# A change to a kernel

A Trainium2 kernel in Tile. Each change is traced through the code before it is run; then its result is given, and at the end why.

## The inputs

From the reference program:

~~~python
D_MODEL = 1024
BATCH = 1
SEQ = 1024
DEPTH = 1
CHUNK = 64
D_INNER = 2 * D_MODEL
SSD_HEAD_DIM = 64
SSD_HEADS = D_INNER // SSD_HEAD_DIM
SSD_GROUPS = 8
SSD_STATE = 128
SSD_CONV = 4
SSD_CONV_DIM = D_INNER + 2 * SSD_GROUPS * SSD_STATE
CONF_DIM = D_MODEL
CONF_KERNEL = 31
PEER_HEADS = 8
PEER_N_KEYS = 128
PEER_EXPERTS = PEER_N_KEYS * PEER_N_KEYS
PEER_TOPK = 16
PEER_KEY_DIM = 256
PEER_HALF = PEER_KEY_DIM // 2
PEER_TOKEN_BLOCK = 128
PLE_DIM = 256
COL_Z = D_INNER
COL_XBC = COL_Z + SSD_CONV_DIM
COL_DT = COL_XBC + SSD_HEADS
COL_GLU = COL_DT + 2 * CONF_DIM
COL_GA = COL_GLU + D_MODEL
IN_COLS = COL_GA + D_MODEL
EPS = 1e-6
kernel_name = "hybrid_ssd_conformer_peer_block"
_first_inputs = setup_inputs
_narrow_inputs = setup_inputs
~~~

The reference program's inputs, by name, type and shape:

~~~text
x: float32 [1, 1024, 1024]
p: float32 [1, 1, 1024, 256]
norm_mix_w: float32 [1, 1024]
w_in: float32 [1, 1024, 10272]
conv_ssd_w: float32 [1, 4, 4096]
conv_ssd_b: float32 [1, 4096]
dt_bias: float32 [1, 32]
a_log: float32 [1, 32]
d_skip: float32 [1, 32]
ssd_norm_w: float32 [1, 2048]
w_ssd_out: float32 [1, 2048, 1024]
conv_dw_w: float32 [1, 31, 1024]
conv_dw_b: float32 [1, 1024]
conv_ln_w: float32 [1, 1024]
conv_ln_b: float32 [1, 1024]
w_conv_out: float32 [1, 1024, 1024]
b_conv_out: float32 [1, 1024]
w_o: float32 [1, 1024, 1024]
norm_ffn_w: float32 [1, 1024]
peer_wq: float32 [1, 1024, 2048]
peer_keys: float32 [1, 8, 2, 128, 128]
peer_u: float32 [1, 16384, 1024]
peer_v: float32 [1, 16384, 1024]
norm_ple_w: float32 [1, 1024]
w_ple_gate: float32 [1, 1024, 1024]
w_ple_proj: float32 [1, 256, 1024]
final_norm_w: float32 [1024]
~~~

## The kernel

This version passes the check below. Parts that the changes do not touch are left out, as marked.

~~~python
from collections import deque
from contextlib import ExitStack, nullcontext
import concourse.bass as bass
import concourse.tile as tile
from concourse import mybir
F32 = mybir.dt.float32
F32R = mybir.dt.float32r
BF16 = mybir.dt.bfloat16
I32 = mybir.dt.int32
U32 = mybir.dt.uint32
AF = mybir.ActivationFunctionType
OP = mybir.AluOpType
AX = mybir.AxisListType
PSUM = bass.MemoryType.PSUM
DRAM = bass.MemoryType.DRAM
D = 1024
KT = D // 128
S = 1024
TH = 512
NB = TH // 128
HB = NB // 2
Q = TH // 2
NG = 8
NE = 16384
EB = NE // 128
EPS = 1e-6
GB = 32
PCOL = {}
_n = 0
for _name, _w in (("nm", 8), ("cw", 128), ("cb", 32), ("sn", 16), ("dw", 248), ("db", 8), ("lw", 8),
                  ("lb", 8), ("bo", 8), ("nf", 8), ("np", 8), ("fn", 8)):
    PCOL[_name] = (_n, _w)
    _n += _w
NPAR = _n
class K:
    def part0(k, tc):
        h = 0
        with tc.tile_pool(name="mid", bufs=1) as k.scope:
            k.hn = k.norm_in(0)
            k.norm_in(1)
            k.mix(h)
    def mix(k, h):
        k.stage(f"glu{h}")
        k.glu_in(h)
        k.stage(f"gates{h}")
        k.ssd_dt(h)
        for i in range(16):
            k.gates_in(h, i)
        k.stage(f"ssd{h}")
        for g in range(NG):
            k.ssd_group(h, g)
            if g == 5:
                k.flush(k.cq)
                k.conformer_mid(h)
        k.ssd_tail()
        if h == 0:
            k.zero_gates(15, k.m)
        k.stage(f"merge{h}")
        k.merge(h)
    def __init__(self, ctx, nc, tc, I, out):
        self.nc, self.tc, self.I, self.out = nc, tc, I, out
        self.sb = ctx.enter_context(tc.tile_pool(name="sb", bufs=1))
        self.ps = ctx.enter_context(tc.tile_pool(name="ps", bufs=1, space=PSUM))
        self.dr = ctx.enter_context(tc.tile_pool(name="dr", bufs=1, space=DRAM))
        self.scope = self.gp = None
        self.b1 = {"A": 13, "F": 9, "U": 9, "cu": 1, "ca": 1}
        self.b3 = {"F": 6, "G": 2}
        self.b4 = {"F": 4, "G": 2, "A": 17}
        self.bufs = self.b1
        self.taps = 0
        self.xeact = False
        self.rawb, self.hlb, self.xkb, self.pb = 3, 3, 9, (3, 3)
        self.chain = (1, 2)
        self.E0, self.G, self.G4, self.vb, self.psb = 48, 2, 4, 4, 4
        self.order = (1, 0)
        self.cq, self.gq, self.sq = deque(), deque(), deque()
        self.cc = self.gc = self.cr = self.gr = 0.0
        self.sr = 0.5
        self.Y = []
        self.m = None
        self.tl = 0
        self.vc = 2.0
        self.sc = 0.0
        self.rates = dict(glu0=(4.0, 0), gates0=(4.0, 0), ssd0=(1.0, 0), merge0=(0, 0), choose0=(0, 0),
                          glu1=(2.0, 3.0), gates1=(2.0, 4.0), ssd1=(0.5, 3.0), merge1=(0, 4.0), choose1=(0, 3.0),
                          up=(0, 4.0), down=(0, 3.0))
        self.sr, self.vc, self.E0 = 1.0, 4.0, 112
    @staticmethod
    def run(q, credit):
        while q and credit > 0:
            try:
                credit -= next(q[0])
            except StopIteration:
                q.popleft()
        return min(credit, 0.0) if q else 0.0
    def tick(self, anchor):
        with self.tc.issue_after(anchor.ins):
            self.cc = self.run(self.cq, self.cc + self.cr)
            self.gc = self.run(self.gq, self.gc + self.gr)
    def flush(self, q):
        self.run(q, 1e9)
    def stage(self, name):
        self.cr, self.gr = self.rates[name]
    def A(self, shape, dtype=F32, tag="A", pool=None):
        t = (pool or self.scope).tile([128, 544 if tag == "cu" else 516], F32, name=tag, tag=tag, bufs=self.bufs[tag])
        n = 1
        for s in shape[1:]:
            n *= s
        v = t[:shape[0], :n]
        if len(shape) == 3:
            v = v.rearrange("p (a b) -> p a b", b=shape[2])
        elif len(shape) == 4:
            v = v.rearrange("p (a b c) -> p a b c", b=shape[2], c=shape[3])
        return v if dtype == F32 else v.bitcast(dtype)
    def rowx(self):
        return self.sb.tile([128, 2, 512], F32R, name="row", tag="row", bufs=8)
    def row(self):
        return self.sb.tile([128, 1024], F32, name="row", tag="row", bufs=8)
    def mmp(self):
        return self.ps.tile([128, 512], F32, name="mm", tag="mm", bufs=self.pb[0])
    def sp(self):
        return self.ps.tile([128, 512], F32, name="sp", tag="sp", bufs=self.pb[1])
    def par(self, name, i, j=None):
        c = PCOL[name][0] + i
        return self.prm[:, c:c + 1]
    def weight(self, src, tag="hl", bufs=None, pool=None):
        nc = self.nc
        raw = self.sb.tile([128, 1024], F32, name="raw", tag="raw", bufs=self.rawb)
        nc.sync.dma_start(raw, src)
        hl = (pool or self.sb).tile([128, 2, 8, 128], F32R, name=tag, tag=tag, bufs=bufs or self.hlb)
        h = hl[:, 0].rearrange("p k c -> p (k c)")
        l = hl[:, 1].rearrange("p k c -> p (k c)")
        nc.scalar.activation(h, raw, AF.Copy)
        self.tick(nc.vector.tensor_tensor(l, raw, h.bitcast(F32), op=OP.subtract))
        return hl
    def split(self, src, t=None):
        if t is None:
            t = self.sb.tile([128, 2, 512], F32R, name="xk", tag="xk", bufs=self.xkb)
        self.nc.scalar.activation(t[:, 0], src, AF.Copy)
        self.nc.vector.tensor_tensor(t[:, 1], src, t[:, 0].bitcast(F32), op=OP.subtract)
        return t
    def mm3(self, ps, w, xs, start=True, stop=True):
        mm = self.nc.tensor.matmul
        n = len(xs)
        for k, x in enumerate(xs):
            mm(ps, w[k][0], x[:, 0], start=start and k == 0, stop=False)
            mm(ps, w[k][0], x[:, 1], start=False, stop=False)
        for k, x in enumerate(xs):
            mm(ps, w[k][1], x[:, 0], start=False, stop=stop and k == n - 1)
    @staticmethod
    def wk(hl, ks=range(8)):
        return [(hl[:, 0, k, :], hl[:, 1, k, :]) for k in ks]
    def rstd(self, sq_tiles, n, eps):
        nc = self.nc
        p = self.sp()
        for k, q in enumerate(sq_tiles):
            nc.tensor.matmul(p, self.ones, q, start=k == 0, stop=k == len(sq_tiles) - 1)
        r = self.A([128, 512])
        nc.scalar.activation(r, p, AF.Ln, scale=1.0 / n, bias=eps)
        nc.scalar.activation(r, r, AF.Exp, scale=-0.5)
        return r
    def setup(self):
        nc, sb, I = self.nc, self.sb, self.I
        c = lambda shape, name, dt=F32: sb.tile(shape, dt, name=name)
# ... lines 165 to 169 left out
        for j in range(2):
            nc.sync.dma_start(self.dsk[64 * j:64 * j + 64], I["dsk"][j::2].partition_broadcast(64))
        self.ones = c([128, 128], "ones")
        nc.vector.memset(self.ones, 1.0)
# ... lines 174 to 190 left out
        nc.gpsimd.iota(self.iop, pattern=[[0, 1]], base=0, channel_multiplier=1,
                       allow_small_or_imprecise_dtypes=True)
        for nm in ("cw", "cb", "dw", "lw", "lb"):
            a, w = PCOL[nm]
            nc.vector.tensor_scalar(self.prm[:, a:a + w], self.prm[:, a:a + w], 0.5, None, op0=OP.mult)
        self.nega = c([32, 1], "nega")
        nc.scalar.activation(self.nega, self.hp[:, 1:2], AF.Exp)
        nc.vector.tensor_scalar(self.nega, self.nega, -1.0, None, op0=OP.mult)
        self.hal = c([128, 32, 3], "hal")
        self.zero = c([128, 512], "zero")
        nc.vector.memset(self.zero, 0.0)
        d = lambda shape, name, dt=F32: self.dr.tile(shape, dt, name=name)
        self.Dcv = [d([8, 128, TH], f"Dcv{h}") for h in range(2)]
        self.Dg = [d([16, 128, TH], f"Dg{h}") for h in range(2)]
        self.Dyn = [d([16, 128, TH], f"Dyn{h}") for h in range(2)]
        self.Dac = [d([32, TH], f"Dac{h}") for h in range(2)]
        self.Dh = [d([8, 128, TH], f"Dh{h}") for h in range(2)]
        self.Dxt = [[d([128, D], f"Dxt{h}_{b}") for b in range(NB)] for h in range(2)]
        self.Didx = [[d([128, 128], f"Didx{h}_{b}", I32) for b in range(NB)] for h in range(2)]
        self.Dgt = [[d([128, 128], f"Dgt{h}_{b}") for b in range(NB)] for h in range(2)]
        self.Du = d([8, 128, 30 + S], "Du")
        for i in range(8):
            nc.sync.dma_start(self.Du[i, :, 0:30], self.zero[:, 0:30])
        self.Dhn = d([KT, 128, TH], "Dhn")
        self.Dst = d([16, 128, 128], "Dst")
        self.DG = d([NE * TH, 1], "DG")
        self.Dxd = d([KT, 128, TH], "Dxd")
        self.scat = []
        self.last = [[] for _ in range(NB)]
        self.DZ = d([EB, 128, TH], "DZ")
    def proj(self, i):
        hl = self.weight(self.I["w_in"][i])
        p = self.mmp()
        self.mm3(p, self.wk(hl), self.hn)
        return p
    def norm_in(self, h):
        nc = self.nc
        xs, sq = [], []
        for k in range(KT):
            x = self.A([128, 512], tag="U" if h else "F")
            nc.sync.dma_start(x, self.I["xT"][:, k, h * TH:(h + 1) * TH])
            q = self.A([128, 512])
            nc.scalar.activation(q, x, AF.Square)
            xs.append(x)
            sq.append(q)
        r = self.rstd(sq, D, self.eps1[:, 0:1])
        hn = []
        for k in range(KT):
            nc.vector.scalar_tensor_tensor(xs[k], xs[k], self.par("nm", k), r, op0=OP.mult, op1=OP.mult)
            if h:
                nc.sync.dma_start(self.Dhn[k], xs[k])
            else:
                hn.append(self.split(xs[k]))
        return hn
    def glu_in(self, h):
        nc = self.nc
        for i in range(8):
            th = self.A([128, 512], tag="F")
            nc.scalar.activation(th, self.proj(57 + i), AF.Tanh, scale=0.5)
            p = self.proj(49 + i)
            nc.vector.scalar_tensor_tensor(th, th, 1.0, p, op0=OP.add, op1=OP.mult)
            nc.sync.dma_start(self.Du[i, :, 30 + h * TH:30 + (h + 1) * TH], th)
            self.cq.append(self.conv31(h, i))
    def conv31(self, h, i):
        nc = self.nc
        u = self.A([128, 542], tag="cu")
        nc.sync.dma_start(u, self.Du[i, :, h * TH:h * TH + 542])
        acc = self.A([128, 512], tag="ca")
        nc.scalar.activation(acc, u[:, 0:512], AF.Identity, scale=self.par("dw", i * 31), bias=self.par("db", i))
        for j in range(1, 31):
            nc.vector.scalar_tensor_tensor(acc, u[:, j:j + 512], self.par("dw", i * 31 + j), acc,
                                           op0=OP.mult, op1=OP.add)
            yield 0.66
        nc.sync.dma_start(self.Dcv[h][i], acc)
    def gates_in(self, h, i):
        th = self.A([128, 512], tag="F")
        self.nc.scalar.activation(th, self.proj(65 + i), AF.Tanh, scale=0.5)
        self.nc.sync.dma_start(self.Dg[h][i], th)
    def ssd_dt(self, h):
        nc = self.nc
        p = self.proj(48)
        x = self.A([32, 512])
        nc.scalar.activation(x, p[:32], AF.Identity, bias=self.hp[:, 0:1])
        rt = self.A([96, 512])
        e = self.A([32, 512])
        nc.scalar.activation(e, x, AF.Abs)
        nc.scalar.activation(e, e, AF.Exp, scale=-1.0)
        t = self.A([32, 512])
        nc.vector.tensor_scalar(t, e, 2.0, None, op0=OP.add)
        nc.vector.reciprocal(t, t)
        nc.vector.tensor_tensor(e, e, t, op=OP.mult)
        s2 = self.A([32, 512])
        nc.vector.tensor_tensor(s2, e, e, op=OP.mult)
        nc.vector.tensor_scalar(t, s2, 1.0 / 17, None, op0=OP.mult)
        for k in range(7, 0, -1):
            nc.vector.scalar_tensor_tensor(t, t, 1.0 / (2 * k + 1), s2, op0=OP.add, op1=OP.mult)
        nc.vector.scalar_tensor_tensor(t, t, 1.0, e, op0=OP.add, op1=OP.mult)
        nc.vector.tensor_scalar(x, x, 0.0, None, op0=OP.max)
        nc.vector.scalar_tensor_tensor(rt[0:32], t, 2.0, x, op0=OP.mult, op1=OP.add)
        la = self.A([32, 512])
        nc.vector.tensor_scalar(la, rt[0:32], self.nega, None, op0=OP.mult)
        ac = self.A([32, 512])
        for c in range(NB):
            s = slice(c * 128, (c + 1) * 128)
            nc.vector.tensor_tensor_scan(ac[:, s], self.ones[:32, :], la[:, s], 0.0, op0=OP.mult, op1=OP.add)
        nc.sync.dma_start(self.Dac[h], ac)
        nc.scalar.activation(rt[64:96], ac, AF.Copy)
        ac3 = ac.rearrange("p (c l) -> p c l", l=128)
        df = self.A([32, 4, 128])
        nc.vector.tensor_tensor(df, ac3[:, :, 127:128].to_broadcast([32, 4, 128]), ac3, op=OP.subtract)
        nc.scalar.activation(rt[32:64].rearrange("p (c l) -> p c l", l=128), df, AF.Exp)
        pt = self.sp()
        for c in range(NB):
            nc.tensor.transpose(pt[:, c * 96:(c + 1) * 96], rt[:, c * 128:(c + 1) * 128], self.ident[:96, :96])
        tm = self.scope.tile([128, 4, 96], F32, name="tm", tag="tm", bufs=2)
        nc.scalar.activation(tm, pt[:, :384].rearrange("p (c l) -> p c l", l=96), AF.Copy)
        self.tm = tm
    def conv4(self, h, ct, p, tag):
# ... lines 309 to 311 left out
        if h == 0:
            nc.gpsimd.memset(r[:, 0:3], 0.0)
            nc.scalar.activation(self.hal[:, ct], r[:, 512:515], AF.Copy)
        else:
            nc.scalar.activation(r[:, 0:3], self.hal[:, ct], AF.Copy)
        c = self.A([128, 512], tag=tag)
        nc.scalar.activation(c, p, AF.Identity, scale=self.par("cw", ct * 4 + 3), bias=self.par("cb", ct))
        for j in range(3):
            nc.vector.scalar_tensor_tensor(c, r[:, j:j + 512], self.par("cw", ct * 4 + j), c,
                                           op0=OP.mult, op1=OP.add)
        th = self.A([128, 512], tag="F")
        self.act = nc.scalar.activation(th, c, AF.Tanh)
        nc.vector.scalar_tensor_tensor(c, th, 1.0, c, op0=OP.add, op1=OP.mult)
        return c
    def ssd_group(self, h, g):
        nc = self.nc
        B = self.conv4(h, 16 + g, self.proj(32 + g), "F")
        C = self.conv4(h, 24 + g, self.proj(40 + g), "F")
        p = self.sp()
        for c in range(NB):
            nc.tensor.transpose(p[:, c * 128:(c + 1) * 128], B[:, c * 128:(c + 1) * 128], self.ident)
        bt = self.A([128, 4, 128])
        nc.scalar.activation(bt, p.rearrange("p (c l) -> p c l", l=128), AF.Copy)
        p = self.sp()
        for c in range(NB):
            s = slice(c * 128, (c + 1) * 128)
            nc.tensor.matmul(p[:, s], B[:, s], C[:, s], start=True, stop=True)
        cb = self.A([128, 4, 128])
        nc.vector.tensor_tensor(cb, p.rearrange("p (c l) -> p c l", l=128),
                                self.mask[:, None, :].to_broadcast([128, 4, 128]), op=OP.mult)
        for i in range(2):
            u = 2 * g + i
            X = self.conv4(h, u, self.proj(16 + u), "A")
            p = self.proj(u)
            z = self.A([128, 512], tag="F")
            self.act = nc.scalar.activation(z, p, AF.Tanh, scale=0.5)
            nc.vector.scalar_tensor_tensor(z, z, 1.0, p, op0=OP.add, op1=OP.mult)
            if i == self.tl:
                self.ssd_tail()
            if h == 0 and self.m is not None:
                self.zero_gates(u - 1, self.m)
            self.m = self.ssd_pair(h, u, X, z, C, bt, cb)
            self.Y.append((h, u, X))
    def ssd_tail(self):
        nc = self.nc
        if not self.Y:
            return
        with self.tc.issue_after(self.act.ins):
            SQ = []
            for h, u, y in self.Y:
                q = self.A([128, 512])
                nc.scalar.activation(q, y, AF.Square)
                SQ.append(q)
            r = self.rstd(SQ, 256, self.eps1[:, 1:2])
        for h, u, y in self.Y:
            nc.vector.scalar_tensor_tensor(y, y, self.par("sn", u), r, op0=OP.mult, op1=OP.mult)
            nc.sync.dma_start(self.Dyn[h][u], y)
        self.Y = []
    def ssd_pair(self, h, u, X, z, C, bt, cb):
        nc = self.nc
        h0 = 2 * u
        tm = self.tm
        ac = self.Dac[h]
        ab = self.scope.tile([128, 2, 512], F32, name="ab", tag="ab", bufs=2)
        nc.sync.dma_start(ab[:].rearrange("p a n -> p (a n)"),
                          ac[h0:h0 + 2, :].rearrange("a n -> (a n)").partition_broadcast(128))
        ea = self.A([128, 512])
        for j in range(2):
            nc.sync.dma_start(ea[64 * j:64 * j + 64], ac[h0 + j, :].partition_broadcast(64))
        nc.scalar.activation(ea, ea, AF.Exp)
        ee = self.scope.tile([128, 2, 4], F32, name="ee", tag="ee", bufs=2)
        nc.scalar.activation(ee, ab[:, :, 127::128], AF.Exp)
        p = self.sp()
        for c in range(NB):
            nc.tensor.transpose(p[:, c * 128:(c + 1) * 128], X[:, c * 128:(c + 1) * 128], self.ident)
        four = lambda t: t.rearrange("p (c j q) -> p c j q", j=2, q=64)
        xd = self.A([128, 512])
        nc.vector.tensor_tensor(four(xd), four(p), tm[:, :, h0:h0 + 2, None].to_broadcast([128, 4, 2, 64]),
                                op=OP.mult)
        xe = self.A([128, 512])
        if self.xeact:
            for c in range(NB):
                for j in range(2):
                    q = c * 128 + j * 64
                    nc.scalar.activation(xe[:, q:q + 64], xd[:, q:q + 64], AF.Copy, scale=tm[:, c, 32 + h0 + j:33 + h0 + j])
        else:
            nc.vector.tensor_tensor(four(xe), four(xd),
                                    tm[:, :, 32 + h0:34 + h0, None].to_broadcast([128, 4, 2, 64]), op=OP.mult)
        p = self.sp()
        for c in range(NB):
            s = slice(c * 128, (c + 1) * 128)
            nc.tensor.matmul(p[:, s], bt[:, c], xe[:, s], start=True, stop=True)
        sh = self.A([128, 4, 128])
        st = [sh[:, c] for c in range(NB)]
        if h == 0:
            nc.gpsimd.memset(st[0], 0.0)
            st.append(self.scope.tile([128, 128], F32, name="se", tag="se", bufs=2))
        else:
            nc.sync.dma_start(st[0], self.Dst[u])
        two = lambda t: t.rearrange("p (j q) -> p j q", q=64)
# ... lines 412 to 418 left out
        nc.vector.tensor_tensor(ea, po, ea, op=OP.mult)
        pd = self.sp()
        M = []
# ... lines 422 to 435 left out
        nc.vector.tensor_tensor(X, X, ea, op=OP.add)
# ... lines 437 to 439 left out
        return m
    def load(self, src, tag="A"):
        t = self.A([128, 512], tag=tag)
        self.nc.sync.dma_start(t, src)
        return t
    def conformer_mid(self, h):
        nc = self.nc
        cv = [self.load(self.Dcv[h][k], "U") for k in range(KT)]
        p = self.sp()
        for k in range(KT):
            nc.tensor.matmul(p, self.ones, cv[k], start=k == 0, stop=k == KT - 1)
        mu = self.A([128, 512], tag="U")
        nc.scalar.activation(mu, p, AF.Copy, scale=1.0 / D)
        for k in range(KT):
            nc.vector.tensor_tensor(cv[k], cv[k], mu, op=OP.subtract)
        p = self.sp()
        for k in range(KT):
            q = self.A([128, 512], tag="U")
            nc.scalar.activation(q, cv[k], AF.Square)
            nc.tensor.matmul(p, self.ones, q, start=k == 0, stop=k == KT - 1)
        r = self.A([128, 512], tag="U")
        nc.scalar.activation(r, p, AF.Ln, scale=1.0 / D, bias=self.eps1[:, 0:1])
        nc.scalar.activation(r, r, AF.Exp, scale=-0.5)
        for k in range(KT):
            nc.vector.scalar_tensor_tensor(cv[k], cv[k], self.par("lw", k), r, op0=OP.mult, op1=OP.mult)
            nc.scalar.activation(cv[k], cv[k], AF.Identity, bias=self.par("lb", k))
            th = self.A([128, 512], tag="U")
            nc.scalar.activation(th, cv[k], AF.Tanh)
            nc.vector.scalar_tensor_tensor(cv[k], th, 1.0, cv[k], op0=OP.add, op1=OP.mult)
        self.cv = cv
    def merge(self, h):
        nc = self.nc
        m = []
        u = [self.split(t) for t in self.cv]
        for i in range(8):
            hl = self.weight(self.I["w_conv_out"][i])
            p = self.mmp()
            self.mm3(p, self.wk(hl), u)
            gt = self.load(self.Dg[h][8 + i])
            y = self.A([128, 512])
            nc.scalar.activation(y, p, AF.Identity, bias=self.par("bo", i))
            nc.vector.scalar_tensor_tensor(gt, gt, 1.0, y, op0=OP.add, op1=OP.mult)
            m.append(gt)
        for kh in range(2):
            ys = [self.split(self.load(self.Dyn[h][8 * kh + k])) for k in range(KT)]
            for i in range(8):
                hl = self.weight(self.I["w_ssd_out"][kh, i])
                p = self.mmp()
                self.mm3(p, self.wk(hl), ys)
                gt = self.load(self.Dg[h][i])
                nc.vector.scalar_tensor_tensor(gt, gt, 1.0, p, op0=OP.add, op1=OP.mult)
                nc.vector.tensor_tensor(m[i], m[i], gt, op=OP.add)
        ms = [self.split(t) for t in m]
        hs = []
        for i in range(8):
            hl = self.weight(self.I["w_o"][i])
            p = self.mmp()
            self.mm3(p, self.wk(hl), ms)
            x = self.load(self.I["xT"][:, i, h * TH:(h + 1) * TH])
            nc.vector.scalar_tensor_tensor(x, p, 0.5, x, op0=OP.mult, op1=OP.add)
            nc.sync.dma_start(self.Dh[h][i], x)
            hs.append(x)
        p = self.sp()
        for k in range(KT):
            q = self.A([128, 512])
            nc.scalar.activation(q, hs[k], AF.Square)
            nc.tensor.matmul(p, self.ones, q, start=k == 0, stop=k == KT - 1)
        r = self.A([128, 512])
        nc.scalar.activation(r, p, AF.Ln, scale=1.0 / D, bias=self.eps1[:, 0:1])
        nc.scalar.activation(r, r, AF.Exp, scale=-0.5)
        self.xn = []
        for k in range(KT):
            nc.vector.scalar_tensor_tensor(hs[k], hs[k], self.par("nf", k), r, op0=OP.mult, op1=OP.mult)
            self.xn.append(self.split(hs[k]))
        for k in range(KT):
            nc.sync.dma_start(self.Dxd[k, :, h * Q:(h + 1) * Q], hs[k][:, Q:TH])
            p = self.sp()
            for b in range(HB):
                nc.tensor.transpose(p[:, b * 128:(b + 1) * 128], hs[k][:, b * 128:(b + 1) * 128], self.ident)
            t = self.A([128, HB, 128])
            nc.scalar.activation(t, p[:, :Q].rearrange("p (c l) -> p c l", l=128), AF.Copy)
            for b in range(HB):
                nc.sync.dma_start(self.Dxt[h][b][:, k * 128:(k + 1) * 128], t[:, b])
    def choose(self, h):
        nc = self.nc
        sv = [self.A([128, 512]) for _ in range(NB)]
        wks = self.scope.tile([128, 2, 128], F32, name="wks", tag="wks", bufs=1)
        for t in range(16):
            hl = self.weight(self.I["peer_wq"][t])
            p = self.mmp()
            self.mm3(p, self.wk(hl), self.xn)
            q = self.A([128, 512])
            nc.scalar.activation(q, p, AF.Copy)
            ky = self.scope.tile([128, 128], F32, name="ky", tag="ky", bufs=2)
            nc.sync.dma_start(ky, self.I["keys"][t])
            p = self.sp()
            for b in range(NB):
                nc.tensor.matmul(p[:, b * 128:(b + 1) * 128], q[:, b * 128:(b + 1) * 128], ky, start=True, stop=True)
            sc = self.A([128, 4, 128])
            nc.scalar.activation(sc, p.rearrange("p (c l) -> p c l", l=128), AF.Copy)
            for b in range(NB):
                v = sv[b][:, t * 16:t * 16 + 16]
                ix = sv[b].bitcast(U32)[:, 256 + t * 16:256 + t * 16 + 16]
                w = wks[:, b % 2]
                nc.vector.max(v[:, 0:8], sc[:, b])
                nc.vector.max_index(ix[:, 0:8], v[:, 0:8], sc[:, b])
                nc.vector.match_replace(w, v[:, 0:8], sc[:, b], -3.0e38)
                nc.vector.max(v[:, 8:16], w)
                nc.vector.max_index(ix[:, 8:16], v[:, 8:16], w)
        return sv
    def choose_block(self, h, b, svt):
        nc = self.nc
        def w_(n, dt=F32):
            return self.A([128, 512], tag="U").bitcast(dt)[:, :n]
# ... lines 554 to 578 left out
        gt = self.gp.tile([128, 128], F32, name="gate", tag="gate", bufs=4)
# ... lines 580 to 582 left out
        sm = self.scope.tile([128, 8], F32, name="sm", tag="sm", bufs=2)
# ... lines 584 to 600 left out
        ab = w_(256, BF16)
# ... lines 602 to 617 left out
        ei = self.gp.tile([128, 128], I32, name="ei", tag="ei", bufs=4)
# ... lines 619 to 627 left out
    def gather_setup(self, h, b):
        nc = self.nc
        ix = self.gp.tile([128, 4, 32], I32, name="ix", tag="ix", bufs=2)
        gt = self.gp.tile([128, 4, 32], F32, name="gt", tag="gt", bufs=2)
        for s in range(4):
            o = slice(32 * s, 32 * s + 32)
            nc.sync.dma_start(ix[o], self.Didx[h][b][:, 32 * s:32 * s + 32].rearrange("(j t) s -> t j s", t=GB))
            nc.sync.dma_start(gt[o], self.Dgt[h][b][:, 32 * s:32 * s + 32].rearrange("(j t) s -> t j s", t=GB))
        act = self.gp.tile([128, 4, 32], F32, name="act", tag="act", bufs=2)
        return h, b, ix, gt, act
    def fetch(self, table, ix, j, s):
        r = self.row()
        m = self.nc.gpsimd.indirect_dma_start(out=r, out_offset=None, in_=self.I[table],
                                          in_offset=bass.IndirectOffsetOnAxis(ap=ix[:, j, s:s + 1], axis=0))
        with self.tc.issue_after(m.ins):
            self.sc = self.run(self.sq, self.sc + self.sr)
        return r
    def gather_up(self, blk):
        h, b, ix, gt, act = blk
        nc = self.nc
        for j in range(4):
            xr = self.gp.tile([128, D], F32, name="xr", tag="xr", bufs=1)
            for s in range(4):
                nc.sync.dma_start(xr[32 * s:32 * s + 32], self.Dxt[h][b][32 * j:32 * j + 32, :])
            for s in range(32):
                r = self.fetch("peer_u", ix, j, s)
                nc.vector.scalar_tensor_tensor(r, r, 1.0, xr, op0=OP.mult, op1=OP.mult, accum_out=act[:, j, s:s + 1])
                yield 1.14
        nc.scalar.activation(act, act, AF.Gelu)
        nc.vector.tensor_tensor(act, act, gt, op=OP.mult)
    def gather_down(self, blk):
        h, b, ix, gt, act = blk
        nc = self.nc
        po = self.ps.tile([128, 2, 512], F32, name="gv", tag="gv", bufs=1)
        for s in range(32):
            if s % 4 == 0:
                sel = self.gp.tile([128, 4, 4, GB], F32, name="sel", tag="sel", bufs=2)
                nc.vector.tensor_tensor(sel, self.m32[:, None, None, :].to_broadcast([128, 4, 4, GB]),
                                        act[:, :, s:s + 4, None].to_broadcast([128, 4, 4, GB]), op=OP.mult)
            rows = [self.fetch("peer_v", ix, j, s) for j in range(4)]
            first = None
            for n in range(2):
                for j in (3, 0, 1, 2):
                    m = nc.tensor.matmul(po[32 * j:32 * j + 32, n, :], sel[:, j, s % 4, :],
                                         rows[j][:, n * 512:(n + 1) * 512], start=s == 0, stop=s == 31)
                    if first is None:
                        first = m
                    else:
                        self.after(m, first, False, "the four column tiles run together")
            yield self.vc
        ot = self.row()
        for n in range(2):
            nc.scalar.activation(ot[:, n * 512:(n + 1) * 512], po[:, n], AF.Copy)
        nc.sync.dma_start(self.Dxt[h][b], ot)
    def gather(self, h, b):
        blk = self.gather_setup(h, b)
        yield from self.gather_up(blk)
        yield from self.gather_down(blk)
    def gathered(self):
        nc = self.nc
        hs = []
        for k in range(KT):
            p = self.sp()
            for n in range(NB):
                h, b = divmod(n, HB)
                t = self.A([128, 128])
                nc.sync.dma_start(t, self.Dxt[h][b][:, k * 128:(k + 1) * 128])
                nc.tensor.transpose(p[:, n * 128:(n + 1) * 128], t, self.ident)
            x = self.resid(0, k)
            nc.vector.tensor_tensor(x, x, p, op=OP.add)
            hs.append(x)
        return hs
    def resid(self, s, k, pool=None):
        x = pool.tile([128, 512], F32, name="acc", tag="acc", bufs=8) if pool else self.A([128, 512])
        for h in range(2):
            self.nc.sync.dma_start(x[:, h * Q:(h + 1) * Q], self.Dh[h][k][:, s * Q:(s + 1) * Q])
        return x
    def zero_gates(self, g, behind):
        nc = self.nc
        v = self.DG[:].rearrange("(a p n) o -> a p (n o)", p=128, n=1024)
        for a in range(4 * g, 4 * g + 4):
            m = nc.sync.dma_start(v[a].rearrange("p (r n) -> p r n", n=512), self.zero[:, None, :].to_broadcast([128, 2, 512]))
            self.after(m, behind, True, "spread over the mixing part")
    def scatter_block(self, db, ei, gt):
        nc, tc = self.nc, self.tc
        for c in range(128):
            m = nc.gpsimd.indirect_dma_start(
                out=self.DG[:], out_offset=bass.IndirectOffsetOnAxis(ap=ei[:, c:c + 1], axis=0),
                in_=gt[:, c:c + 1], in_offset=None, compute_op=OP.add)
            i = c // 16 * 16
            prev = self.last[db][i - 16:i] if i else []
            for q in self.scat:
                if q not in prev:
                    tc.declare_no_dep(m.ins, q.ins, reason="other tokens, or other experts of one token")
            for q in prev:
                self.after(m, q, True, "another head's expert may be the same")
            if self.scat:
                self.after(m, self.scat[0], False, "behind the one that waits for the zeros")
            self.last[db].append(m)
            self.scat.append(m)
            yield 1.0
    def after(self, m, q, sync, reason):
        c = mybir.DependencyClass
        r = mybir.DependencyReason
        self.tc.add_manual_dep(m.ins, q.ins.name, mybir.DependencyInfo(c.Sync if sync else c.NoSync,
                                                                       r.DATA if sync else r.SCHED_ONLY),
                               reason=reason)
    def dense_in(self):
        self.dx = [self.split(self.zt(self.Dxd[k], "F")) for k in range(KT)]
    def dense_acc(self):
        self.keep = [self.mmp() for _ in range(self.pb[0])]
        self.acc = [self.resid(1, i, self.ap) for i in range(8)]
        self.n = 0
    def zt(self, src=None, tag="F"):
        z = self.A([128, 512], tag=tag)
        if src is not None:
            self.nc.sync.dma_start(z, src)
        return z
    def dense_up(self, e, tag="F"):
        hl = self.weight(self.I["peer_ut"][e])
        p = self.sp()
        self.mm3(p, self.wk(hl), self.dx)
        z = self.zt(tag=tag)
        self.nc.scalar.activation(z, p, AF.Gelu)
        return z
    def dense_down(self, es, zs, fused):
# ... lines 754 to 756 left out
        R = len(keep)
        ps, vs = [], []
        for e, z in zip(es, zs):
# ... lines 760 to 766 left out
            if fused:
                ps.append(self.split(z, self.scope.tile([128, 2, 512], F32R, name="pz", tag="pz", bufs=self.psb)))
# ... lines 769 to 775 left out
        G = len(es)
# ... lines 777 to 784 left out
    def finish(self, s, hs):
# ... lines 786 to 799 left out
        nc.scalar.activation(r, p, AF.Ln, scale=1.0 / D, bias=self.eps1[:, 0:1])
        nc.scalar.activation(r, r, AF.Exp, scale=-0.5)
        xs = []
# ... lines 803 to 807 left out
        for i in range(8):
            if i % 4 == 0:
                pj = self.weight(self.I["w_ple_proj"][i // 4])
            pp = self.mmp()
            self.mm3(pp, self.wk(pj, (2 * (i % 4), 2 * (i % 4) + 1)), pt)
            hl = self.weight(self.I["w_ple_gate"][i])
            p = self.mmp()
            self.mm3(p, self.wk(hl), xs)
            th = self.A([128, 512])
            nc.scalar.activation(th, p, AF.Tanh, scale=0.5)
            nc.vector.scalar_tensor_tensor(th, th, 1.0, pp, op0=OP.add, op1=OP.mult)
            nc.vector.scalar_tensor_tensor(hs[i], th, 0.5, hs[i], op0=OP.mult, op1=OP.add)
            q = self.A([128, 512])
            nc.scalar.activation(q, hs[i], AF.Square)
            nc.tensor.matmul(pq, self.ones, q, start=i == 0, stop=i == 7)
        r = self.A([128, 512])
        nc.scalar.activation(r, pq, AF.Ln, scale=1.0 / D, bias=self.eps1[:, 0:1])
        nc.scalar.activation(r, r, AF.Exp, scale=-0.5)
        for i in range(8):
            nc.vector.scalar_tensor_tensor(hs[i], hs[i], self.par("fn", i), r, op0=OP.mult, op1=OP.mult)
            nc.sync.dma_start(cols(self.out[i]), hs[i].rearrange("p (h q) -> p h q", h=2))
def body(nc, tc, I, out, **kw):
    with ExitStack() as ctx:
        k = K(ctx, nc, tc, I, out)
        for n, v in kw.items():
            setattr(k, n, {**getattr(k, n), **v} if isinstance(v, dict) else v)
        k.setup()
        k.gp = ctx.enter_context(tc.tile_pool(name="gp", bufs=1))
        k.down = iter(())
        k.bufs = k.b1
        with tc.tile_pool(name="mid", bufs=1) as k.scope:
            k.hn = k.norm_in(0)
            k.norm_in(1)
            for h in range(2):
                k.mix(h)
                k.stage(f"choose{h}")
                sv = k.choose(h)
                if h == 0:
                    k.hn = [k.split(k.load(k.Dhn[i])) for i in range(KT)]
                    for b in range(HB):
                        k.gq.append(k.choose_block(h, b, sv[b]))
                        k.gq.append(k.gather(h, b))
                    for b in range(HB, NB):
                        k.gq.insert(2 * b - 3, k.choose_block(h, b, sv[b]))
                else:
                    for b in range(HB):
                        k.gq.appendleft(k.choose_block(h, b, sv[b]))
                        k.gq.append(k.gather(h, b))
                    for b in range(HB, NB):
                        k.gq.appendleft(k.choose_block(h, b, sv[b]))
            k.stage("up")
            k.dense_in()
            for e in range(k.E0):
                nc.sync.dma_start(k.DZ[e], k.dense_up(e))
            k.flush(k.sq)
        k.stage("down")
        k.ap = ctx.enter_context(tc.tile_pool(name="acc", bufs=1))
        k.bufs = k.b3
        with tc.tile_pool(name="dense", bufs=1) as k.scope:
            k.dense_acc()
            for e in range(k.E0, EB, k.G):
                es = range(e, min(e + k.G, EB))
                k.dense_down(es, [k.dense_up(e) for e in es], True)
        k.bufs = k.b4
        with tc.tile_pool(name="end", bufs=1) as k.scope:
            for e in range(0, k.E0, k.G4):
                es = range(e, min(e + k.G4, k.E0))
                k.dense_down(es, [k.zt(k.DZ[e]) for e in es], False)
            k.cr = k.gr = 0.0
            k.flush(k.gq)
            for s in k.order:
                k.finish(s, k.acc if s else k.gathered())
def layouts(x, p, norm_mix_w, w_in, conv_ssd_w, conv_ssd_b, dt_bias, a_log, d_skip, ssd_norm_w, w_ssd_out,
            conv_dw_w, conv_dw_b, conv_ln_w, conv_ln_b, w_conv_out, b_conv_out, w_o, norm_ffn_w, peer_wq,
            peer_keys, peer_u, peer_v, norm_ple_w, w_ple_gate, w_ple_proj, final_norm_w):
    import numpy as np
    A = np.asarray
    c = np.ascontiguousarray
    def fm(a):
        return c(A(a).T.reshape(-1, 128, a.shape[0]).transpose(1, 0, 2))
    def wt(a):
        a = A(a)
        return c(a.reshape(a.shape[0] // 128, 128, a.shape[1] // 128, 128).transpose(2, 1, 0, 3)).reshape(
            a.shape[1] // 128, 128, a.shape[0])
    def vec(a):
        return A(a).reshape(-1, 128).T
    w = A(w_in[0])
    win = np.concatenate([wt(w[:, :6144]), wt(w[:, 6144:6272]), wt(w[:, 6176:])])
    par = np.concatenate([
        vec(norm_mix_w[0]),
        A(conv_ssd_w[0]).T.reshape(32, 128, 4).transpose(1, 0, 2).reshape(128, 128),
        vec(conv_ssd_b[0]), vec(ssd_norm_w[0]),
        A(conv_dw_w[0]).T.reshape(8, 128, 31).transpose(1, 0, 2).reshape(128, 248),
        vec(conv_dw_b[0]), vec(conv_ln_w[0]), vec(conv_ln_b[0]), vec(b_conv_out[0]), vec(norm_ffn_w[0]),
# ... lines 902 to 915 left out
def kernel(**inputs):
# ... lines 917 to 920 left out
    arrays, I = {}, {}
    for name, a in layouts(**inputs).items():
        arrays[f"in_{name}_dram"] = a
        I[name] = nc.dram_tensor(f"in_{name}_dram", a.shape, mybir.dt.from_np(a.dtype), kind="ExternalInput").ap()
    out = nc.dram_tensor("out_0_dram", (8, 128, S), F32, kind="ExternalOutput").ap()
# ... lines 926 to 930 left out
~~~

## The check

Each version is built for the chip and then run in the instruction-level simulator with its race detector on. The run must end, and the outputs must be finite and agree with the reference within bounds. A version can fail by a data race, a semaphore race, a deadlock, NaN or inf, wrong values, a read of memory that it has not written, or a refusal by the build. The simulator fills memory that was never written with NaN and refuses most reads of bytes that still belong to an earlier tile. Tile gives a tile its slot at its first write; tiles of one tag take their slots in the order in which the code first writes them, while other ready work may be reordered; a deadlock over slots is found when the kernel is built.

## Change 1, to the kernel above

~~~diff
--- before.py
+++ after.py
@@ -1,5 +1,6 @@
 from collections import deque
-from contextlib import ExitStack, nullcontext
+from contextlib import ExitStack
+from itertools import chain, islice
 import concourse.bass as bass
 import concourse.tile as tile
 from concourse import mybir
@@ -34,14 +35,15 @@
 NPAR = _n
 class K:
     def part0(k, tc):
-        h = 0
         with tc.tile_pool(name="mid", bufs=1) as k.scope:
-            k.hn = k.norm_in(0)
-            k.norm_in(1)
-            k.mix(h)
+            k.begin()
+            k.mix(0)
+    def begin(k):
+        hn = [k.norm_in(0), k.norm_in(1)]
+        k.stage("glu")
+        k.glu_in(hn)
+        k.hn = hn[0]
     def mix(k, h):
-        k.stage(f"glu{h}")
-        k.glu_in(h)
         k.stage(f"gates{h}")
         k.ssd_dt(h)
         for i in range(16):
@@ -81,8 +83,8 @@
         self.tl = 0
         self.vc = 2.0
         self.sc = 0.0
-        self.rates = dict(glu0=(4.0, 0), gates0=(4.0, 0), ssd0=(1.0, 0), merge0=(0, 0), choose0=(0, 0),
-                          glu1=(2.0, 3.0), gates1=(2.0, 4.0), ssd1=(0.5, 3.0), merge1=(0, 4.0), choose1=(0, 3.0),
+        self.rates = dict(glu=(4.0, 0), gates0=(4.0, 0), ssd0=(2.0, 0), merge0=(0, 0), choose0=(0, 0),
+                          gates1=(0, 6.0), ssd1=(0, 3.0), merge1=(0, 4.0), choose1=(0, 3.0),
                           up=(0, 4.0), down=(0, 3.0))
         self.sr, self.vc, self.E0 = 1.0, 4.0, 112
     @staticmethod
@@ -93,6 +95,12 @@
             except StopIteration:
                 q.popleft()
         return min(credit, 0.0) if q else 0.0
+    @staticmethod
+    def weave(a, b):
+        for x in a:
+            yield x
+            yield from islice(b, 1)
+        yield from b
     def tick(self, anchor):
         with self.tc.issue_after(anchor.ins):
             self.cc = self.run(self.cq, self.cc + self.cr)
@@ -102,7 +110,7 @@
     def stage(self, name):
         self.cr, self.gr = self.rates[name]
     def A(self, shape, dtype=F32, tag="A", pool=None):
-        t = (pool or self.scope).tile([128, 544 if tag == "cu" else 516], F32, name=tag, tag=tag, bufs=self.bufs[tag])
+        t = (pool or self.scope).tile([128, {"cu": 1054, "ca": 1024, "F": 516}.get(tag, 512)], F32, name=tag, tag=tag, bufs=self.bufs[tag])
         n = 1
         for s in shape[1:]:
             n *= s
@@ -197,7 +205,7 @@
         nc.scalar.activation(self.nega, self.hp[:, 1:2], AF.Exp)
         nc.vector.tensor_scalar(self.nega, self.nega, -1.0, None, op0=OP.mult)
         self.hal = c([128, 32, 3], "hal")
-        self.zero = c([128, 512], "zero")
+        self.zero = c([128, 256], "zero")
         nc.vector.memset(self.zero, 0.0)
         d = lambda shape, name, dt=F32: self.dr.tile(shape, dt, name=name)
         self.Dcv = [d([8, 128, TH], f"Dcv{h}") for h in range(2)]
@@ -237,31 +245,37 @@
         hn = []
         for k in range(KT):
             nc.vector.scalar_tensor_tensor(xs[k], xs[k], self.par("nm", k), r, op0=OP.mult, op1=OP.mult)
+            hn.append(self.split(xs[k], self.rowx() if h else None))
             if h:
                 nc.sync.dma_start(self.Dhn[k], xs[k])
-            else:
-                hn.append(self.split(xs[k]))
         return hn
-    def glu_in(self, h):
+    def glu_in(self, hn):
         nc = self.nc
         for i in range(8):
-            th = self.A([128, 512], tag="F")
-            nc.scalar.activation(th, self.proj(57 + i), AF.Tanh, scale=0.5)
-            p = self.proj(49 + i)
-            nc.vector.scalar_tensor_tensor(th, th, 1.0, p, op0=OP.add, op1=OP.mult)
-            nc.sync.dma_start(self.Du[i, :, 30 + h * TH:30 + (h + 1) * TH], th)
-            self.cq.append(self.conv31(h, i))
-    def conv31(self, h, i):
-        nc = self.nc
-        u = self.A([128, 542], tag="cu")
-        nc.sync.dma_start(u, self.Du[i, :, h * TH:h * TH + 542])
-        acc = self.A([128, 512], tag="ca")
-        nc.scalar.activation(acc, u[:, 0:512], AF.Identity, scale=self.par("dw", i * 31), bias=self.par("db", i))
+            wb = self.weight(self.I["w_in"][57 + i])
+            wa = self.weight(self.I["w_in"][49 + i])
+            for h in range(2):
+                p = self.mmp()
+                self.mm3(p, self.wk(wb), hn[h])
+                th = self.A([128, 512], tag="F")
+                nc.scalar.activation(th, p, AF.Tanh, scale=0.5)
+                p = self.mmp()
+                self.mm3(p, self.wk(wa), hn[h])
+                nc.vector.scalar_tensor_tensor(th, th, 1.0, p, op0=OP.add, op1=OP.mult)
+                nc.sync.dma_start(self.Du[i, :, 30 + h * TH:30 + (h + 1) * TH], th)
+            self.cq.append(self.conv31(i))
+    def conv31(self, i):
+        nc = self.nc
+        u = self.A([128, 30 + S], tag="cu")
+        nc.sync.dma_start(u, self.Du[i])
+        acc = self.A([128, S], tag="ca")
+        nc.scalar.activation(acc, u[:, 0:S], AF.Identity, scale=self.par("dw", i * 31), bias=self.par("db", i))
         for j in range(1, 31):
-            nc.vector.scalar_tensor_tensor(acc, u[:, j:j + 512], self.par("dw", i * 31 + j), acc,
+            nc.vector.scalar_tensor_tensor(acc, u[:, j:j + S], self.par("dw", i * 31 + j), acc,
                                            op0=OP.mult, op1=OP.add)
-            yield 0.66
-        nc.sync.dma_start(self.Dcv[h][i], acc)
+            yield 1.2
+        for h in range(2):
+            nc.sync.dma_start(self.Dcv[h][i], acc[:, h * TH:(h + 1) * TH])
     def gates_in(self, h, i):
         th = self.A([128, 512], tag="F")
         self.nc.scalar.activation(th, self.proj(65 + i), AF.Tanh, scale=0.5)
@@ -706,7 +720,7 @@
         nc = self.nc
         v = self.DG[:].rearrange("(a p n) o -> a p (n o)", p=128, n=1024)
         for a in range(4 * g, 4 * g + 4):
-            m = nc.sync.dma_start(v[a].rearrange("p (r n) -> p r n", n=512), self.zero[:, None, :].to_broadcast([128, 2, 512]))
+            m = nc.sync.dma_start(v[a].rearrange("p (r n) -> p r n", n=256), self.zero[:, None, :].to_broadcast([128, 4, 256]))
             self.after(m, behind, True, "spread over the mixing part")
     def scatter_block(self, db, ei, gt):
         nc, tc = self.nc, self.tc
@@ -836,25 +850,19 @@
         k.down = iter(())
         k.bufs = k.b1
         with tc.tile_pool(name="mid", bufs=1) as k.scope:
-            k.hn = k.norm_in(0)
-            k.norm_in(1)
+            k.begin()
             for h in range(2):
                 k.mix(h)
                 k.stage(f"choose{h}")
                 sv = k.choose(h)
+                cb = [k.choose_block(h, b, sv[b]) for b in range(NB)]
+                gb = [k.gather(h, b) for b in range(HB)]
                 if h == 0:
                     k.hn = [k.split(k.load(k.Dhn[i])) for i in range(KT)]
-                    for b in range(HB):
-                        k.gq.append(k.choose_block(h, b, sv[b]))
-                        k.gq.append(k.gather(h, b))
-                    for b in range(HB, NB):
-                        k.gq.insert(2 * b - 3, k.choose_block(h, b, sv[b]))
+                    k.gq.extend([cb[0], cb[1], k.weave(gb[0], chain(cb[2], cb[3])), gb[1]])
                 else:
-                    for b in range(HB):
-                        k.gq.appendleft(k.choose_block(h, b, sv[b]))
-                        k.gq.append(k.gather(h, b))
-                    for b in range(HB, NB):
-                        k.gq.appendleft(k.choose_block(h, b, sv[b]))
+                    k.gq.extendleft([cb[1], cb[0], cb[3], cb[2]])
+                    k.gq.extend(gb)
             k.stage("up")
             k.dense_in()
             for e in range(k.E0):
~~~

### Trace

1. The hunks in order.
- Imports: `nullcontext` goes, `chain` and `islice` come.
- `part0`/`begin`/`mix`: GLU leaves `mix` and runs once for both halves.
- `rates`: `glu` replaces `glu0`/`glu1`; `ssd0`, `gates1` and `ssd1` change.
- `weave`: a new generator.
- `A`: tile widths become 1054 (`cu`), 1024 (`ca`), 516 (`F`), otherwise 512.
- `zero`: 512 to 256 columns.
- `norm_in`: both halves are split, the second into tag `row`.
- `glu_in`/`conv31`: two halves per weight; convolution over 1024 columns.
- `zero_gates`: source broadcast [128,4,256].
- `body`: queue order of `choose_block` and `gather`.

2. Names. `weave` is a staticmethod and `k.weave` reaches it. In `body`, `chain` is the imported function; the attribute `self.chain` is separate. No printed line uses `nullcontext`. Stages looked up are `glu`, `gates0/1`, `ssd0/1`, `merge0/1`, `choose0/1`, `up` and `down`; each has an entry, so no printed lookup misses.

3. Does `rowx` overrun tag `row`? It has 8 buffers of 2*512*4 = 4096 bytes, equal to the [128,1024] row tile. `norm_in(1)` writes eight, k=0..7, and nothing else takes `row` until `fetch`. The last reads are the matmuls of `hn[1]` at i=7. The first `fetch` comes through `gq`, filled after `choose(0)`. The eight slots suffice and all have an end.

4. `norm_in` slots. Half 0 takes 8 of 9 `F` and 8 of 9 `xk`; half 1 takes 8 of 9 `U`. Each half uses nine of 13 `A`, for the squares and `r`. A split writes `t[:, 0]` then `t[:, 1]` before any matmul reads either. `Dhn[k]` is still written from the normalized `xs[k]`, as `body` reloads it.

5. `glu_in`, trip i=0: `wb` and `wa` hold two of three `hl`; h=0 and h=1 each take two PSUM tiles from `mm`, which has three. Each product is 512 fp32, one bank. The third PSUM tile waits on no later one: the tanh frees the first, the `scalar_tensor_tensor` frees the second. At i=1 `wb` takes the third `hl`, and `wa` takes the slot that i=0's `wb` frees after its h=1 matmuls. i=7 is the same. Weight rows are 57..64 and 49..56, as before. No slot cycle appears.

6. `conv31`. `Du[i]` is 30+1024 = 1054 wide and `u` is 1054. Columns 0..29 come from `self.zero[:, 0:30]`; 30..541 and 542..1053 from the two `th` DMAs, all written before the generator is queued, and Tile orders the DRAM read after them. j=1 reads 1..1024, j=15 reads 15..1038, j=30 reads 30..1053. The accumulator is 1024 wide in SBUF; no PSUM limit applies. The outputs go to `Dcv[0][i]` and `Dcv[1][i]`, 512 each. For the second half the old read began at 512, so output t at 512+t uses the same samples.

7. Are all convolutions finished before `conformer_mid`? The call at h=0, g=5 flushes `cq`, so by then all eight generators have run and `Dcv[0]` and `Dcv[1]` are both traced. At h=1 the queue is empty and the loads read existing data. `cu` and `ca` have one buffer each and the generators run one after another, so each slot frees through its own last read or store.

8. Does a width of 512 cut a tile? Printed `A`, `U` and `G` requests reach at most 512 elements. `conv4` reads `r[:, 512:515]`; the allocation of `r` is left out and its tag is not printed. `F` keeps 516, which fits 515. Nothing printed runs over.

9. `zero_gates`: `v[a]` is [128,1024] = 4*256, matching the broadcast. Only `Du` and this use of `zero` are printed. The bytes written are still all zeros, with the sync dependency kept.

10. Space in bytes. Growth: `cu` 2176 to 4216, `ca` 2064 to 4096, `A` minus 208, `U` minus 144, `zero` minus 1024; net +2696. `sb` rings: 32768 + 12288 + 24576 + 36864 = 106496. `gp`: 15360. New `mid`: 26624 + 18576 + 18432 + 4216 + 4096 plus 14464 of small tags = 86408. Subtotal 208264. Constants, several in left-out lines, come to about 5.1 KB by use, near 213.4 KB. The Trainium skill gives about 208 KiB (212992) after descriptor scratch. The sum lies within a few hundred bytes either side, with constants, allocator settings and possible `**kw` values unseen. This step cannot be closed. The trims of `zero` and `A` in the same diff are consistent with a layout made to fit.

11. Queue order at h=0. Old: cb0, cb2, g0, cb3, cb1, g1. New: cb0, cb1, then g0 woven with cb2 and cb3, then g1. `gather(0,0)` reads `Didx[0][0]` and `Dgt[0][0]` from cb0; g1 reads those of cb1, now earlier. `islice(b, 1)` on a persistent `chain` takes one step each; the tail `yield from b` completes it. No read precedes its writer.

12. Could held `sv` tiles starve tag `A`? Four are held when `ssd_dt(1)` starts; it takes x, rt, e, t, s2, la, ac and df, eight, so 12 of 13. After 17 ticks of 6 credits, 102 are spent, so cb0 and cb1 have probably released theirs. Formerly two were also held through g0. The cost of `choose_block` is left out. Starvation is not shown.

13. Could tag `U` lock? `conformer_mid(1)` needs eight `cv` plus `mu`, all nine. It runs after about 102 + 36*3 = 210 credits. If cb2 or cb3 were then suspended holding `U` tiles, a cycle could arise; the old order had g0 in progress there. How long the blocks run is unprinted. Possible, not established.

14. h=1: `extendleft([cb[1], cb[0], cb[3], cb[2]])` gives cb2, cb3, cb0, cb1 ahead of the remaining queue, and `gb` at the end. `ei` and `gate` have four buffers; cb2 and cb3 take those of the finished cb0 and cb1 of h=0, then cb0 and cb1 need the earlier scatters, traced from the fetches of g0 and g1. Scatters to `DG` stay behind the first one through `self.after`.

15. Weighing. Data flow, indices and DRAM ordering hold on the printed lines. The open risks are the space margin, then a slot cycle in `U` or `A`. The riskiest new access is the 1024-column read `u[:, j:j + S]`, closed by `30 + S` in both `Du` and `u`. A pass is forecast, with build refusal the main alternative.

Verdict before the run: it passes the check (chance of passing: 63 in 100).

### Result

The version was refused by the build.

~~~text
ValueError: Not enough space for pool "mid" with 84.53125 kb per partition, max_allocated=0 in MemoryType.SB. There was 83.21875 kb per partition left
  Pool allocated at kernel.py:852
  line 935, in kernel: body(nc, tc, I, out)
  line 844, in body: with ExitStack() as ctx:
~~~

## Trying a fix

Step 10 left this open: the wider `cu` and `ca` bring `mid` to 84.53125 KB against 83.21875 left, so 1344 bytes must go. A `tm` tile takes 1536; half 0's last reads precede half 1's write, so one buffer serves.

~~~diff
--- before.py
+++ after.py
@@ -317,5 +317,5 @@
         for c in range(NB):
             nc.tensor.transpose(pt[:, c * 96:(c + 1) * 96], rt[:, c * 128:(c + 1) * 128], self.ident[:96, :96])
-        tm = self.scope.tile([128, 4, 96], F32, name="tm", tag="tm", bufs=2)
+        tm = self.scope.tile([128, 4, 96], F32, name="tm", tag="tm", bufs=1)
         nc.scalar.activation(tm, pt[:, :384].rearrange("p (c l) -> p c l", l=96), AF.Copy)
         self.tm = tm
~~~

Dropping 1536 bytes brings `mid` to 83.03125 KB, 192 bytes below what is left. The second `tm` write now waits for half 0's pairs, all traced before `ssd_dt(1)`, so that wait closes no cycle. The later pools hold no wider tiles than before. What remains is a fault hidden by the refusal, chiefly a slot cycle in `U` or `A` from the woven blocks. Chance of passing: 80 in 100.

The patched version passed the check.

The run confirms that one `tm` buffer frees enough room and that the woven queue order then runs within the slots left; the patched version was not run on a chip. The patch cures the fault. That half 0's last reads of `tm` come before half 1's write is read off the printed uses; lines of `ssd_pair` and `choose_block` are left out. It gives up the overlap of half 1's `tm` copy with half 0's last reads of `tm`. One `ab` buffer fewer would free 4096 bytes, untested.

## Why change 1 failed

The message reports a breach of this rule: in SBUF, a pool's slots, for each tag `bufs` times its largest tile padded to 32 bytes, must fit in what the pools already open leave. The passing kernel was protected by 992 spare bytes. The change grew `mid` by 3360 padded bytes, and cutting `zero` to 256 columns returned only 1024 of them, from outside the pool.

On a chip. The build refuses this version, so no program exists and nothing reaches a chip.

The trace in hindsight. Step 10 found the right place and then left it open. Its 86408 for `mid` omits padding: 16 bytes on each of nine `F` tiles and 8 on `cu`, 152 in all. Its net growth of 2696 becomes 2336 padded.

Its own total, "near 213.4 KB", already exceeded the 212992 it quoted, yet it was read as lying "within a few hundred bytes either side". It also took the trims of `zero` and `A` as a sign of "a layout made to fit", trusting intent over the sum. Step 15 then forecast a pass.

Printed uses decide it. The rings, `gp` and padded `mid` give 208416. `ones`, `zero`, `prm`, `hal`, `nega`, `ident`, `mask` and `m32` add at least 5056, reaching 213472.

The refusal left the possible cycles of steps 12 and 13 untested. The patched version keeps `"A": 13`, `"U": 9` and the new queue order, and it passed, so neither cycle occurs there.

To carry over. When a change widens or adds tiles or buffers in a nearly full SBUF, sum every slot of the pools open at the same time with its 32-byte padding, add the constants whose widths their uses show, and treat a total above the usable size as the forecast, whatever trims accompany it.
